# A change to a kernel

A Trainium2 kernel in raw Bass for eight cores. Each change is traced through the code before it is run; then its result is given, and at the end why.

## The inputs

From the reference program:

~~~python
D_MODEL = 2048
BATCH = 4
SEQ = 2048
DEPTH = 1
DEC_BATCH = 128
DEC_SEQ = 4
PAST_LEN = 16384
D_MIX = D_MODEL
D_POOL = D_MIX // 2
D_SSM = D_MIX - D_POOL
POOL_WINDOWS = (2, 4, 8, 16)
N_POOL_GROUPS = len(POOL_WINDOWS)
POOL_GROUP_DIM = D_POOL // N_POOL_GROUPS
POOL_BUF = max(POOL_WINDOWS) - 1
SSM_GROUP_CH = 16
N_SSM_GROUPS = D_SSM // SSM_GROUP_CH
SSM_STATE = 64
N_MEM = 256
N_XHEADS = 4
XHEAD_DIM = D_MODEL // N_XHEADS
D_FF = 5632
CONV_W = 3
CONV_BUF = CONV_W - 1
ALPHA = (2.0 * DEPTH) ** 0.25
BETA = (8.0 * DEPTH) ** -0.25
LN_EPS = 1e-5
~~~

The reference program's inputs, by name, type and shape, before any split over the cores:

~~~text
x_prompt: float32 [4, 2048, 2048]
x_sample: float32 [128, 4, 2048]
mem_prompt: float32 [4, 256, 2048]
state_pool: float32 [1, 128, 15, 1024]
state_ssm_re: float32 [1, 128, 64, 64]
state_ssm_im: float32 [1, 128, 64, 64]
state_conv: float32 [1, 128, 2, 5632]
cache_mem_k: float32 [1, 128, 256, 4, 512]
cache_mem_v: float32 [1, 128, 256, 4, 512]
w_in: float32 [1, 2048, 2048]
w_pool: float32 [1, 4, 256, 256]
pool_scale: float32 [1, 1024]
lambda_re: float32 [1, 64, 64]
lambda_im: float32 [1, 64, 64]
log_step: float32 [1, 64]
b_re: float32 [1, 64, 64, 16]
b_im: float32 [1, 64, 64, 16]
c_re: float32 [1, 64, 16, 64]
c_im: float32 [1, 64, 16, 64]
d_skip: float32 [1, 1024]
w_glu: float32 [1, 1024, 1024]
b_glu: float32 [1, 1024]
w_out: float32 [1, 2048, 2048]
ln1_g: float32 [1, 2048]
ln1_b: float32 [1, 2048]
w_q: float32 [1, 2048, 2048]
w_k: float32 [1, 2048, 2048]
w_v: float32 [1, 2048, 2048]
w_o: float32 [1, 2048, 2048]
ln2_g: float32 [1, 2048]
ln2_b: float32 [1, 2048]
w_gate: float32 [1, 2048, 5632]
w_up: float32 [1, 2048, 5632]
conv_w: float32 [1, 3, 5632]
conv_b: float32 [1, 5632]
w_down: float32 [1, 5632, 2048]
ln3_g: float32 [1, 2048]
ln3_b: float32 [1, 2048]
~~~

## The kernel

This version passes the check below. Parts that the changes do not touch are left out, as marked.

~~~python
import numpy as np
import contextlib
import concourse.bass as bass
import concourse.mybir as mybir
from concourse.bass_utils import run_bass_kernel_spmd
F32 = mybir.dt.float32
BF16 = mybir.dt.bfloat16
AF = mybir.ActivationFunctionType
ALU = mybir.AluOpType
AX = mybir.AxisListType
NCORES = 8
D = 2048
KC = 16
DP = 1024
G = 64
NST = 64
CH = 16
DFF = 5632
FC = 44
# ... lines 20 to 36 left out
NPW = 48
# ... lines 38 to 44 left out
OFF_UUP = 100352
OFF_BT = 104640
# ... lines 47 to 49 left out
OFF_E = 139520
OFF_XOWN = 165888
OFF_XT = 172288
OFF_LNT = 192800
# ... lines 54 to 57 left out
B_BF = 6
class Signals:
# ... lines 60 to 67 left out
    def up(self, name, key, by=1):
        s = self.sem(name)
        self.count[name] += by
        self.table[name, key] = self.count[name]
        return s, by
    def dma(self, name, key):
        return self.up(name, key, 16)
    def at(self, name, key):
        return self.sem(name), (1 if self.known is None else self.known[name, key])
# ... lines 77 to 84 left out
        self.bank, self.before, self.after, self.level, self.turn = [], [], [], {}, 0
# ... lines 86 to 93 left out
def build_program(nc, sig, io):
    def din(name, shape):
        io["ins"][name] = nc.dram_tensor(name, list(shape), F32, kind="ExternalInput").ap()
        return io["ins"][name]
    def dout(name, shape):
        return nc.dram_tensor(name, list(shape), F32, kind="ExternalOutput").ap()
    def sb(name, shape, dt, off):
        nbytes = int(np.prod(shape[1:])) * (2 if dt == BF16 else 4)
        assert off % 32 == 0 and off + nbytes <= SB_END, (name, off, nbytes)
        return nc.alloc_sbuf_tensor_at(name, list(shape), dt, offset=SB_BASE + off).ap()
    xp = din("xp", [8, 128, KC, 128])
    xo = din("xo", [8, 128, KC, 128])
# ... lines 106 to 112 stand in the diff
    ssm_in = {n: din(n, [128, 32]) for n in ("lre", "lim", "lstep")}
    ssm_in.update({n: din(n, [128, 32, CH]) for n in ("bre", "bim", "cre", "cim")})
    mvals = din("mvals", [128, NPW])
    cst_bf = din("cst_bf", [128, 320])
    dskT = din("dskT", [128, G])
    h0_d = din("h0", [128, 2, 32, 16])
    w_glu = din("w_glu", [2, 128, 8, 512])
    b_glu = din("b_glu", [128, 8])
    xr = din("xr", [128, KC, NCOL])
    w_out = din("w_out", [8, 128, KC, 256])
    ones_d = din("ones_bf", [128, 128])
    ln_d = {n: din(n, [128, KC]) for n in ("ln1_g", "ln1_b", "ln2_g", "ln2_b", "ln3_g", "ln3_b")}
    memT = din("memT", [128, KC, NMEM])
    w_k = din("w_k", [8, 128, KC, 256])
    w_v = din("w_v", [8, 128, KC, 256])
    w_q = din("w_q", [8, 128, KC, 256])
    w_o = din("w_o", [8, 128, KC, 256])
    kTs = din("kTs", [16, 128, KC, NMEM])
    vs = din("vs", [16, 128, 2, D])
    w_gate = din("w_gate", [22, 128, KC, 256])
# ... lines 133 to 142 stand in the diff
    p_mem_v = dout("p_mem_v", [2, 128, D])
    p_conv = dout("p_conv", [128, FC, 2])
    s_conv = dout("s_conv", [128, FC, 16, 2])
    yT = dout("yT", [128, KC, NCOL])
    PS = [nc.alloc_psum_tensor("psb%d" % i, [128, 512], F32).ap() for i in range(6)]
    PSBF = [nc.alloc_psum_tensor("psbf%d" % i, [128, 1024], BF16).ap() for i in range(2)]
    Xre = sb("Xre", [128, 32, 8, CH], BF16, 0)
    Xim = sb("Xim", [128, 32, 8, CH], BF16, 8192)
    Yre = sb("Yre", [128, 32, 17, CH], BF16, OFF_Y)
    Yim = sb("YimN", [128, 32, 17, CH], BF16, OFF_Y + 17408)
    A = [sb("A%d" % i, [128, 32, NPW], F32, OFF_Y + 6144 * i) for i in range(4)]
    PWre = sb("PWre", [128, 32, NPW], F32, 51200)
    PWim = sb("PWim", [128, 32, NPW], F32, 57344)
    UT = sb("UT", [128, G, 2, K1], BF16, OFF_UT)
    sm, o = {}, OFF_UT
    for n in ("bre", "bim", "cre", "cim", "BBre", "BBim", "ncim"):
        sm[n] = sb("sm_" + n, [128, 32, CH], F32, o); o += 2048
# ... lines 160 to 162 left out
    UUP = sb("UUP", [128, G, 8, CH], BF16, OFF_UUP)
    UUO = sb("UUO", [128, G, 8, CH], BF16, OFF_UUO)
    XPRE = [sb("XPRE%d" % i, [128, KC, 128], BF16, OFF_UUO + 4096 * i) for i in range(4)]
    WIS = [sb("WIS%d" % i, [128, KC, 512], BF16, OFF_WIS + 16384 * i) for i in range(2)]
    XOWN = sb("XOWN", [128, 8, KC, 128], BF16, OFF_XOWN)
    o = OFF_MISC
    XSH = sb("XSH", [128, KC, 96], BF16, o)
    HB = sb("HB", [128, 9, 2, 32], F32, o); o += 3072
    DSK = sb("DSK", [128, G], F32, o); o += 256
    COEF = sb("COEF", [128, 32, 8], F32, o); o += 1024
    MV = sb("MV", [128, NPW], F32, o); o += 192
    PSC = sb("PSC", [128, 8], F32, o); o += 32
# ... lines 175 to 184 stand in the diff
    L256 = sb("L256", [128, 4, 32], F32, o); o += 512
    BG = sb("BGLU", [128, 8], F32, o); o += 32
# ... lines 187 to 199 stand in the diff
    H0 = sb("H0", [128, 2, 32, 16], F32, o); o += 4096
# ... lines 201 to 206 stand in the diff
    o += 4096
    TMP = [sb("TMP%d" % par, [128, 2, 128], F32, o + 1024 * par) for par in range(2)]
    Z2 = sb("Z2", [MR, 8, 16, 8, CH], BF16, 161792)
# ... lines 210 to 213 left out
    BT = sb("BTt", [128, KC, NCOL], BF16, OFF_BT)
# ... lines 215 to 219 left out
    MT = sb("MT", [128, KC, NMEM], BF16, OFF_BT)
    STG = [sb("STG%d" % i, [128, 256], F32, OFF_BT + 8192 + 2048 * i) for i in range(2)]
# ... lines 222 to 227 left out
    GS = sb("GS", [128, 16, 6], F32, o); o += 384
    AS = sb("AS", [128, 16, 4], F32, o); o += 256
    CW = sb("CW", [128, FC, 4], F32, o); o += 704
    FL = sb("FL", [128, 1], F32, o)
    SCV = sb("SCV", [128, FC, 16, 2], F32, OFF_LNT)
    PCV = sb("PCV", [128, FC, 2], F32, OFF_LNT + 5632)
    SL = sb("SL", [128, NCOL], BF16, OFF_LNT + 5632 + 352)
    UE = [sb("UE%d" % i, [128, NCOL], BF16, OFF_LNT + 8768 + 2208 * i) for i in range(2)]
    ACTG = [sb("ACTG%d" % i, [128, 8, NCOL], BF16, OFF_BT + 17440 * i) for i in range(2)]
# ... lines 237 to 240 left out
    t_us = [tiles.new() for _ in range(2)]
    TR_ORDER = [("p", i) for i in range(8)] + [("o", i) for i in range(8)] + [("s", i) for i in range(2)]
    t_tr = {k: tiles.new(B_BF + i % 2) for i, k in enumerate(TR_ORDER)}
    t_p = {m: (tiles.new(), tiles.new(), tiles.new(drains=2)) for m in range(8)}
# ... lines 245 to 252 left out
        for g2 in (2 * q, 2 * q + 1):
# ... lines 254 to 292 left out
    def n_f(gi):
        return 8 if gi < NGRP - 1 else FC - 8 * (NGRP - 1)
# ... lines 295 to 305 left out
    before = tiles.before
# ... lines 307 to 309 left out
    def full(t):
        return sig.sem("tile_full"), t + 1
# ... lines 312 to 317 left out
        return sig.up("bank%d_drained" % tiles.bank[t], t)
    def drained(t, n=None):
        v = tiles.after[t] if n is None else before[t] + n
# ... lines 321 to 331 stand in the diff
        w_free[key] = last_in.get(slot)
        last_in[slot] = last_tile
        w_view[key] = buf[:, 0:kcw * ncols].rearrange("p (k n) -> p k n", n=ncols)
    for m in range(8):
        plan_load("ip", m, ("ip", m), KC, 128, t_p[m][2])
    j = 0
    for b in range(2):
        plan_load("main", j, ("glu", b), 8, 512, t_glu[4 * b + 3][2]); j += 1
    for b in range(8):
        plan_load("main", j, ("out", b), KC, 256, t_out[2 * b + 1][2]); j += 1
    for b in range(8):
        plan_load("main", j, ("k", b), KC, 256, t_k[2 * b + 1]); j += 1
    for b in range(8):
        plan_load("main", j, ("v", b), KC, 256, t_v[b, 1]); j += 1
    for b in range(8):
        plan_load("main", j, ("q", b), KC, 256, t_q[2 * b + 1][2]); j += 1
    for q in range(16):
        i_last = 36 + 4 * q + 3
        plan_load("main", j, ("sk", q), KC, NMEM, t_s[i_last]); j += 1
        plan_load("main", j, ("sv", q), 2, D, t_o[i_last]); j += 1
    for b in range(8):
        plan_load("main", j, ("wo", b), KC, 256, t_wo[2 * b + 1][2]); j += 1
    last_in["3a"] = last_in["3b"] = last_in[3]
    for b in range(22):
        plan_load("gu", 2 * b, ("g", b), KC, 256, t_g[2 * b + 1][2])
        plan_load("gu", 2 * b + 1, ("u", b), KC, 256, t_up[2 * b + 1][2])
    j = 0
    for gi in range(NGRP):
        for nb in range(8):
            plan_load("dn", j, ("d", gi, nb), n_f(gi), 256, t_dn[gi, 2 * nb + 1][2]); j += 1
# ... lines 362 to 366 left out
    def pe_program(pe):
# ... lines 368 to 380 left out
        for half in range(2):
            t = t_us[half]
# ... lines 383 to 387 left out
        pe.wait_ge(*drained(t_u["o", 1, 7]))
        for src, i in TR_ORDER:
            t = t_tr[src, i]
# ... lines 391 to 398 stand in the diff
            else:
                U = UUP if src == "p" else UUO
# ... lines 401 to 403 left out
        for m in range(8):
            W = w_view["ip", m]
            pe.wait_ge(*w_ready(("ip", m)))
            ta, tb, tc = t_p[m]
            for t in t_p[m]:
# ... lines 409 to 418 left out
        def stage_a1(q):
            for par in range(2):
                pe.wait_ge(*free(t_b[q, par]))
            for gi in range(2):
                g2 = 2 * q + gi
                pe.wait_ge(*sig.at("d4", g2))
                for part, Xt in ((0, Xre), (1, Xim)):
                    for par in range(2):
                        ins = pe.matmul(out=bank(t_b[q, par])[:, gi * 256:(gi + 1) * 256], lhsT=sc_view(Xt[prow[par], g2, :, :]),
                                        rhs=D4[g2 % 4][prow[par], 4 * part:4 * part + 4, :].rearrange("p a n -> p (a n)"),
# ... lines 429 to 447 left out
        for i in (("o", 6), ("o", 7), ("s", 0), ("s", 1)):
            pe.wait_ge(*drained(t_tr[i]))
# ... lines 450 to 453 left out
        pe.wait_ge(*sig.at("wpl", 0))
        for m in range(8):
            g = m // 2
            if m % 2 == 0:
                pe.wait_ge(*sig.at("pt_done", 2 * g + 1))
# ... lines 459 to 466 left out
        def stage_a2(q):
            for par in range(2):
                pe.wait_ge(*free(t_t[q, par]))
            for gi in range(2):
                g2 = 2 * q + gi
# ... lines 472 to 477 left out
        def stage_b2(q):
# ... lines 479 to 485 left out
            for gi in range(2):
                g2 = 2 * q + gi
# ... lines 488 to 655 left out
    def evacuate(eng, is_act, out, src):
        if is_act:
            return eng.activation(out=out, in_=src, func=AF.Copy)
        return eng.tensor_copy(out=out, in_=src)
    def tr_copies(eng, me):
        eng.wait_ge(*sig.at("table_step", "last_y"))
        for n, (src, i) in enumerate(TR_ORDER):
            if (n % 2 == 0) != (me == "act"):
                continue
            t = t_tr[src, i]
# ... lines 666 to 672 left out
    def act_program(act):
# ... lines 674 to 681 left out
        for src, half, s8 in U_ORDER:
# ... lines 683 to 685 left out
            act.activation(out=U[:, 32 * half:32 * half + 32, s8, :], in_=bank(t).rearrange("p (g c) -> p g c", c=CH),
                           func=AF.Copy).then_inc(*drain(t))
        for half in range(2):
            t = t_us[half]
            act.wait_ge(*full(t))
            act.activation(out=UUs4[:, 32 * half:32 * half + 32, :], in_=bank(t)[0:64, :].rearrange("p (g c) -> p g c", c=CH),
                           func=AF.Copy).then_inc(*drain(t))
        tr_copies(act, "act")
        act.wait_ge(*sig.at("e_zero", 1))
        for m in range(8):
            ta, tb, _ = t_p[m]
            e0 = E[m % 2]
# ... lines 698 to 706 stand in the diff
                act.wait_ge(*full(t))
                act.activation(out=BCT[q % 2][par].rearrange("p g t n -> p (g t n)"), in_=bank(t), func=AF.Copy).then_inc(*drain(t))
        bct_copies(0)
        for q in range(16):
            if q + 1 < 16:
                bct_copies(q + 1)
            for g2 in (2 * q, 2 * q + 1):
                t = t_sp[g2]
                act.wait_ge(*full(t))
                act.activation(out=SP[:, g2, :, :], in_=bank(t)[:, 0:2 * K1].rearrange("p (r k) -> p r k", r=2),
                               func=AF.Copy).then_inc(*drain(t))
        act.wait_ge(*sig.at("psc", 0))
        for m in range(8):
            for t, (c0, c1) in zip(t_wp[m], BLOCKS):
                act.wait_ge(*full(t))
                act.activation(out=ABT[:, m, c0:c1], in_=bank(t)[:, 0:c1 - c0], func=AF.Copy, scale=PSC[:, m:m + 1]).then_inc(*drain(t))
        def t_copies(q):
            for par in range(2):
                t = t_t[q, par]
                act.wait_ge(*drained(t, 1))
                act.activation(out=TDO[q % 2][par][:, :, 128:256], in_=bank(t).rearrange("p (g n) -> p g n", g=2)[:, :, 128:256],
                               func=AF.Copy).then_inc(*drain(t))
        t_copies(0)
        for q in range(16):
            if q + 1 < 16:
                t_copies(q + 1)
            for par in range(2):
# ... lines 734 to 736 left out
                act.activation(out=zv, in_=bank(t)[0:MR, :].rearrange("p (g j c) -> p g j c", g=2, c=CH),
                               func=AF.Gelu_apprx_tanh).then_inc(*drain(t))
        for m in range(8):
            t = t_z[m, 0]
            act.wait_ge(*full(t))
            act.activation(out=ZT[:, m, 0:512].rearrange("p (j k) -> p j k", k=64),
                           in_=bank(t)[:, 0:8 * ZR].rearrange("p (j k) -> p j k", k=ZR)[:, :, 1:65], func=AF.Copy).then_inc(*drain(t))
# ... lines 744 to 753 left out
        def layer_norm(i, grid):
# ... lines 755 to 759 left out
            if i == 2:
                act.wait_ge(*sig.at("scv", 0))
                act.wait_ge(*sig.at("pcv", 0))
            inv = 1.0 / D
            for b, (c0, c1) in enumerate(BLOCKS):
# ... lines 765 to 767 left out
                act.activation(out=p1[:, 0:n], in_=p1[:, 0:n], func=AF.Copy, scale=inv).then_inc(*drain(s1[b]))
# ... lines 769 to 773 left out
            for kc in range(KC):
                TMPS = LNT[2] if kc % 2 == 0 else LNT[0]
                act.wait_ge(*drained(s2[2], 2 + kc))
                act.activation(out=RT[:, kc, :], in_=TMPS, func=AF.Identity, scale=GB[i][:, 0, kc:kc + 1],
                               bias=GB[i][:, 1, kc:kc + 1]).then_inc(*sig.up("ln_out_a", (i, kc)))
        act.wait_ge(*full(t_out[15][2]))
        layer_norm(0, t_out)
        for mo in range(16):
            t = t_k[mo]
            act.wait_ge(*full(t))
            act.activation(out=KT[:, mo, :], in_=bank(t)[:, 0:NMEM], func=AF.Copy).then_inc(*drain(t))
        for blk in range(8):
            for mt in range(2):
                t = t_v[blk, mt]
                act.wait_ge(*full(t))
                act.activation(out=VV[:, mt, blk * 256:(blk + 1) * 256], in_=bank(t)[:, 0:256], func=AF.Copy).then_inc(*drain(t))
        act.wait_ge(*sig.at("stg0", 15))
        act.wait_ge(*sig.at("stg1", 15))
        for mo in range(16):
            for t, (c0, c1) in zip(t_q[mo], BLOCKS):
                act.wait_ge(*full(t))
                act.activation(out=QT[:, mo, c0:c1], in_=bank(t)[:, 0:c1 - c0], func=AF.Copy, scale=SCALE).then_inc(*drain(t))
        for i in range(NA + 2):
# ... lines 797 to 804 left out
            if 0 <= i - 2 < NA:
# ... lines 806 to 812 left out
                act.activation(out=dst, in_=bank(t)[:, 0:512].rearrange("p (d k) -> p d k", d=4)[:, :, 0:n],
                               func=AF.Copy).then_inc(*drain(t))
        act.wait_ge(*full(t_wo[15][2]))
        layer_norm(1, t_wo)
        act.wait_ge(*sig.at("ln_out_a", (1, KC - 1)))
# ... lines 818 to 820 left out
        for f in range(FC):
# ... lines 822 to 824 left out
            if f >= 2:
                act.wait_ge(*sig.at("conv_t", (f - 2, "w0")))
            act.activation(out=ge[:, 0:364], in_=bank(ta)[:, 0:364], func=AF.Copy).then_inc(*drain(ta))
            act.wait_ge(*full(tb))
            act.activation(out=ge[:, 364:728], in_=bank(tb)[:, 0:364], func=AF.Copy).then_inc(*drain(tb))
            act.wait_ge(*full(tc))
            act.activation(out=ge[:, 728:C_SMP], in_=bank(tc)[:, 0:C_SMP - 728], func=AF.Copy).then_inc(*drain(tc))
            act.wait_ge(*full(t_up[f][0]))
            if f >= 2:
                act.wait_ge(*sig.at("act_g", f - 2))
            act.activation(out=ue[:, 0:364], in_=bank(t_up[f][0])[:, 0:364], func=AF.Copy).then_inc(*drain(t_up[f][0]))
# ... lines 836 to 842 stand in the diff
                act.wait_ge(*sig.at("silu", (f - 1, 0)))
            act.wait_ge(*sig.at("ge_halo", f))
            act.activation(out=CA, in_=ge[:, 0:C_SMP], func=AF.Identity, scale=w2, bias=bb).then_inc(*sig.up("conv_a", f))
            act.activation(out=AS, in_=GS[:, :, 2:6], func=AF.Identity, scale=w2, bias=bb).then_inc(*sig.up("conv_as", f))
            act.wait_ge(*sig.at("conv_t", (f, "w0")))
# ... lines 848 to 850 left out
            act.wait_ge(*sig.at("conv_t", (f, "s0")))
# ... lines 852 to 855 left out
    def dve_program(dve):
# ... lines 857 to 870 left out
        bi = MV.unsqueeze(1).to_broadcast([128, 32, NPW])
        tt(A[0], bc(sm["th"], NPW), bi, ALU.mult)
        step(tt(A[1], bc(sm["a"], NPW), bi, ALU.mult), "mag")
# ... lines 874 to 899 left out
        t1 = T[0][:, 0:512].rearrange("p (g c) -> p g c", c=CH)
        t2 = T[1][:, 0:512].rearrange("p (g c) -> p g c", c=CH)
        tt(t1, bc(sm["kre"], CH), sm["bre"], ALU.mult)
        step(tt(t2, bc(sm["kim"], CH), sm["bim"], ALU.mult))
        step(tt(sm["BBre"], t1, t2, ALU.subtract))
        tt(t1, bc(sm["kre"], CH), sm["bim"], ALU.mult)
        step(tt(t2, bc(sm["kim"], CH), sm["bre"], ALU.mult))
        step(tt(sm["BBim"], t1, t2, ALU.add))
        step(ts(sm["ncim"], sm["cim"], -1.0, ALU.mult))
        def powers_times(h, ns, i0, pairs, last):
            gs = slice(8 * h, 8 * h + 8)
            v1 = T[0][:, 0:8 * ns * CH].rearrange("p (g s c) -> p g s c", s=ns, c=CH)
            v2 = T[1][:, 0:8 * ns * CH].rearrange("p (g s c) -> p g s c", s=ns, c=CH)
            pre = PWre[:, gs, i0:i0 + ns].unsqueeze(3).to_broadcast([128, 8, ns, CH])
            pim = PWim[:, gs, i0:i0 + ns].unsqueeze(3).to_broadcast([128, 8, ns, CH])
            bs = lambda v: v[:, gs, :].unsqueeze(2).to_broadcast([128, 8, ns, CH])
# ... lines 916 to 924 left out
        for m in range(8):
            _, _, tc = t_p[m]
            nst = m // 2 + 1
            e0, es0 = E[m % 2], Es[m % 2]
            dve.wait_ge(*full(tc))
# ... lines 930 to 936 stand in the diff
            dve.tensor_copy(out=PPS[:, m, :], in_=e0[:, 1:16, 65]).then_inc(*sig.up("pps", m))
# ... lines 938 to 944 stand in the diff
            rw = 1.0 / float(1 << nst)
            dve.wait_ge(*sig.at("sum_" + me, (m, nst - 1, 1)))
            if m == 0:
                dve.wait_ge(*sig.at("invc", 0))
            def sub(out, a, e):
                return dve.scalar_tensor_tensor(out=out, in0=a, scalar=rw, in1=e, op0=ALU.mult, op1=ALU.subtract)
            sub(PT[:, m, 0:896].rearrange("p (s k) -> p s k", k=64), cur[:, 0:14, 2:66], e0[:, 0:14, 2:66])
            sub(PT[:, m, 896:C_SMP].rearrange("p (s k) -> p s k", k=65), cur[:, 14:16, 1:66], e0[:, 14:16, 1:66])
            sub(PT[:, m, C_SMP:NCOL].rearrange("p (i q) -> p q i", q=16), curs[:, :, 15:19], es0[:, :, 15:19])
            tmpc = curs[:, :, 0]
            dve.tensor_tensor(out=tmpc, in0=cur[:, :, 2], in1=INVC[:, m, :], op=ALU.mult).then_inc(*sig.up("first_sum", m))
            dve.wait_ge(*sig.at("first_sum", m))
            dve.tensor_tensor(out=PT[:, m, 0:896:64], in0=tmpc[:, 0:14], in1=e0[:, 0:14, 2], op=ALU.subtract)
            dve.tensor_tensor(out=PT[:, m, 897:C_SMP:65], in0=tmpc[:, 14:16], in1=e0[:, 14:16, 2],
                              op=ALU.subtract).then_inc(*sig.up("pt_done", m))
        for hf in range(2):
# ... lines 961 to 963 left out
            dve.wait_ge(*(sig.at("hb", (0, 8)) if hf else sig.at("pt_done", 7)))
# ... lines 965 to 1038 left out
        def layer_norm(i, grid):
# ... lines 1040 to 1061 left out
            for kc in range(KC):
                TMPS = LNT[2] if kc % 2 == 0 else LNT[0]
                if kc >= 2:
                    dve.wait_ge(*sig.at("ln_out_a", (i, kc - 2)))
# ... lines 1066 to 1110 left out
        def stt(out, in0, sc, in1):
            return dve.scalar_tensor_tensor(out=out, in0=in0, scalar=sc, in1=in1, op0=ALU.mult, op1=ALU.add)
        dve.wait_ge(*sig.at("ln_out_a", (1, KC - 1)))
        dve.wait_ge(*sig.at("cw", 0))
        def conv(gi):
            for f in range(8 * gi, 8 * gi + n_f(gi)):
                tc = t_g[f][2]
                ge, ue = GE[f % 2], UE[f % 2]
                dve.wait_ge(*full(tc))
# ... lines 1120 to 1125 stand in the diff
                for t, (c0, c1) in list(zip(t_up[f], BLOCKS))[1:]:
                    dve.wait_ge(*full(t))
                    dve.tensor_copy(out=ue[:, c0:c1], in_=bank(t)[:, 0:c1 - c0]).then_inc(*drain(t))
# ... lines 1129 to 1135 left out
                stt(ca_end, pair(ge, 832, 65)[:, :, 0:64], w1, ca_end).then_inc(*sig.up("conv_t", (f, "w1")))
                dve.wait_ge(*sig.at("conv_t", (f, "w1")))
                stt(CA[:, 128:896], ge[:, 0:768], w0, CA[:, 128:896])
                ca_two = pair(CA, 0, 64)
# ... lines 1140 to 1146 stand in the diff
                dve.wait_ge(*sig.at("silu", (f, 1)))
                dve.wait_ge(*drained(t_up[f][0]))
                dve.wait_ge(*drained(t_up[f][2]))
# ... lines 1150 to 1167 left out
    def pool_sums(eng, me, m):
        cur, curs, ci = E[m % 2], Es[m % 2], m % 2
        base = 4 if me == "pool" else 2
        for st in range(m // 2 + 1):
            d = 1 << st
            ni = base if ci != base else base + 1
            nx, nxs = E[ni], Es[ni]
            if st:
                eng.wait_ge(*sig.at("sum_" + me, (m, st - 1, 0)))
            eng.tensor_tensor(out=nx[:, d:16, :], in0=cur[:, d:16, :], in1=cur[:, 0:16 - d, :], op=ALU.add)
            eng.tensor_tensor(out=nx[:, 0:d, 1:66], in0=cur[:, 0:d, 1:66], in1=cur[:, 16 - d:16, 0:65],
# ... lines 1179 to 1183 left out
            cur, curs, ci = nx, nxs, ni
# ... lines 1185 to 1211 left out
    def pool_program(pool):
        def load(key, src):
            if w_free[key] is not None:
                pool.wait_ge(*full(w_free[key]))
            pool.dma_start(out=w_view[key], in_=src, max_dma_last_dim=8192).then_inc(*sig.dma(w_slot[key], key))
        tt = lambda out, a, b, op: pool.tensor_tensor(out=out, in0=a, in1=b, op=op)
        pool.dma_start(out=XPRE[0], in_=xp[0], max_dma_last_dim=8192).then_inc(*sig.dma("xp0", 0))
        pool.dma_start(out=WIS[0], in_=w_in_s[0], max_dma_last_dim=8192).then_inc(*sig.dma("wis0", 0))
        for s8 in range(1, 4):
            pool.dma_start(out=XPRE[s8], in_=xp[s8], max_dma_last_dim=8192).then_inc(*sig.dma("xp%d" % s8, s8))
        pool.dma_start(out=WIS[1], in_=w_in_s[1], max_dma_last_dim=8192).then_inc(*sig.dma("wis1", 0))
        pool.dma_start(out=CST, in_=cst_bf).then_inc(*sig.dma("cst", 0))
        pool.dma_start(out=ONES, in_=ones_d).then_inc(*sig.dma("ones", 0))
# ... lines 1225 to 1235 left out
        for s8 in range(4, 8):
            pool.wait_ge(*full(t_u["p", 1, s8 - 4]))
            pool.dma_start(out=XPRE[s8 % 4], in_=xp[s8], max_dma_last_dim=8192).then_inc(*sig.dma("xp%d" % (s8 % 4), s8))
        for s8 in range(8):
            pool.dma_start(out=XOWN[:, s8], in_=xo[s8], max_dma_last_dim=8192).then_inc(*sig.dma("xo%d" % s8, 0))
        pool.dma_start(out=XSH, in_=xsh, max_dma_last_dim=8192).then_inc(*sig.dma("xsh", 0))
        load(("ip", 0), w_in_p[0])
# ... lines 1243 to 1279 stand in the diff
            if g2 >= 4:
# ... lines 1281 to 1286 stand in the diff
            hstep_n[0] += 1
            ins.then_inc(*sig.up("h0_step", k))
            pool.wait_ge(*sig.at("h0_step", k))
# ... lines 1290 to 1302 left out
        hstep(tt(H0, H0, SP[:, :, :, 128:K1].rearrange("p g r k -> p r g k"), ALU.add), "out")
        pool.wait_ge(*sig.at("hb", (1, 8)))
        CP = [t.rearrange("p g k -> p (g k)")[:, 0:480].rearrange("p (g b k) -> p g b k", b=4, k=15) for t in TQ]
# ... lines 1306 to 1313 stand in the diff
        load(("glu", 1), w_glu[1])
        pool.wait_ge(*full(t_z[7, 1]))
        for b in range(8):
            load(("out", b), w_out[b])
# ... lines 1318 to 1331 left out
        pool.dma_start(out=MT, in_=memT, max_dma_last_dim=8192).then_inc(*sig.dma("mem", 0))
        for b in range(8):
            load(("k", b), w_k[b])
        for b in range(8):
            load(("v", b), w_v[b])
        for b in range(8):
            load(("q", b), w_q[b])
        for q in range(16):
            load(("sk", q), kTs[q])
            load(("sv", q), vs[q])
        for b in range(8):
            load(("wo", b), w_o[b])
        layer_norm(1, t_wo)
        pool.wait_ge(*full(t_ln[1][1][2]))
        def gate_up(gi):
            for b in range(4 * gi, 4 * gi + n_f(gi) // 2):
                if b == 0:
                    load(("g", 0), w_gate[0])
                load(("u", b), w_up[b])
                if b + 1 < 22:
                    load(("g", b + 1), w_gate[b + 1])
        def down(gi):
            for nb in range(8):
                load(("d", gi, nb), w_down[gi, nb][:, 0:n_f(gi), :])
# ... lines 1356 to 1361 left out
    def sp_program(sp):
        for n in ("lstep", "lre", "lim"):
            sp.dma_start(out=sm[n], in_=ssm_in[n]).then_inc(*sig.dma("ld_" + n, 0))
        sp.dma_start(out=MV, in_=mvals).then_inc(*sig.dma("mv", 0))
        for n in ("bre", "bim", "cre", "cim"):
            sp.dma_start(out=sm[n], in_=ssm_in[n]).then_inc(*sig.dma("ld_" + n, 0))
        sp.dma_start(out=DSK, in_=dskT).then_inc(*sig.dma("dsk", 0))
        sp.dma_start(out=PSC, in_=pscale).then_inc(*sig.dma("psc", 0))
        sp.dma_start(out=BG, in_=b_glu).then_inc(*sig.dma("bglu", 0))
        for i in range(3):
            sp.dma_start(out=GB[i][:, 0, :], in_=ln_d["ln%d_g" % (i + 1)]).then_inc(*sig.dma("gb%d" % i, 0))
# ... lines 1373 to 1390 stand in the diff
        sp.dma_start(out=H0, in_=h0_d).then_inc(*sig.dma("h0", 0))
        sp.wait_ge(*sig.at("hb", (1, 8)))
        sp.dma_start(out=p_ssm, in_=HB[:, 8, :, :]).then_inc(*sig.dma("p_ssm", 0))
        sp.wait_ge(*sig.at("h0_step", "out"))
        sp.dma_start(out=s_ssm, in_=H0).then_inc(*sig.dma("s_ssm", 0))
        sp.wait_ge(*full(t_y[15, 1]))
        for q in range(4):
            sp.dma_start(out=RT[:, 4 * q:4 * q + 4, :], in_=xr[:, 4 * q:4 * q + 4, :]).then_inc(*sig.dma("xr%d" % q, 0))
        for mo in range(16):
            sp.wait_ge(*drained(t_k[mo]))
            sp.dma_start(out=p_mem_k[mo], in_=STG[mo % 2]).then_inc(*sig.dma("stg%d" % (mo % 2), mo // 2))
        for blk in range(8):
            for mt in range(2):
                sp.wait_ge(*drained(t_v[blk, mt]))
                sp.dma_start(out=p_mem_v[mt, :, blk * 256:(blk + 1) * 256],
                             in_=STG[mt]).then_inc(*sig.dma("stg%d" % mt, 8 + blk))
# ... lines 1407 to 1416 stand in the diff
        sp.dma_start(out=s_conv, in_=SCV).then_inc(*sig.dma("scv", 0))
# ... lines 1418 to 1424 stand in the diff
        def _(e):
            pe_program(e)
# ... lines 1427 to 1438 left out
def _tile_w(w, ncols):
    K, N = w.shape
    return np.ascontiguousarray(w.reshape(K // 128, 128, N // ncols, ncols).transpose(2, 1, 0, 3))
def _fm(v, nch):
    return np.ascontiguousarray(v.reshape(nch, 128).T)
def prep_shared(inp):
    sh = {}
    w_in = inp["w_in"][0]
    sh["w_in_p"] = _tile_w(w_in[:, :DP], 128)
    sh["w_in_s"] = _tile_w(w_in[:, DP:], 512)
    sh["w_pool"] = np.ascontiguousarray(inp["w_pool"][0].reshape(4, 2, 128, 256).transpose(0, 2, 1, 3))
    sh["pscale"] = _fm(inp["pool_scale"][0], 8)
    return sh
def _tokens(x):
    return np.ascontiguousarray(x.reshape(64, 2, 8, KC, 128).transpose(2, 4, 3, 1, 0).reshape(8, 128, KC, 128))
def prep_core(inp, c):
# ... lines 1455 to 1459 left out
    xs = inp["x_sample"][16 * c:16 * c + 16]
    smp = xs.transpose(2, 1, 0).reshape(KC, 128, NSMP)
# ... lines 1462 to 1468 stand in the diff
        for s in range(16):
            invc[:, m, s] = 1.0 / (min(s + 1, w) if half == 0 else w)
    d["invc"] = invc
    return d
def prep_shared_ssm(inp):
    sh = {}
    pl = lambda a: np.ascontiguousarray(a.reshape(32, 2, 64, *a.shape[2:]).transpose(1, 2, 0, *range(3, a.ndim + 1))
                                        .reshape(128, 32, *a.shape[2:]))
    lre, lim = inp["lambda_re"][0], inp["lambda_im"][0]
    sh["lre"], sh["lim"] = pl(lre), pl(lim)
    sh["lstep"] = pl(np.broadcast_to(inp["log_step"][0][:, None], (G, NST)))
# ... lines 1480 to 1482 left out
    mv = np.concatenate([-np.arange(16), np.arange(17), 16 * np.arange(2, 17)]).astype(np.float32)
    sh["mvals"] = np.ascontiguousarray(np.broadcast_to(mv[None], (128, NPW)))
    ident = np.eye(128, dtype=np.float32)
    sidx = np.arange(128) // 16
    mask = (sidx[None, :] >= sidx[:, None]).astype(np.float32)
    i64 = np.concatenate([np.eye(64, dtype=np.float32)] * 2, 0)
    sh["cst_bf"] = np.ascontiguousarray(np.concatenate([ident, mask, i64], 1))
    dsk = inp["d_skip"][0].reshape(G, CH)
    sh["dskT"] = np.ascontiguousarray(np.tile(dsk.T, (8, 1)))
    return sh
def prep_core_ssm(inp, c):
    d = {}
    pl = lambda a: a.reshape(32, 2, 64, 16).transpose(1, 2, 0, 3).reshape(128, 32, 16)
    hre = inp["state_ssm_re"][0, 16 * c:16 * c + 16].transpose(1, 2, 0)
    him = inp["state_ssm_im"][0, 16 * c:16 * c + 16].transpose(1, 2, 0)
    d["h0"] = np.ascontiguousarray(np.stack([pl(hre), pl(him)], 1))
    return d
def prep_shared_rest(inp):
# ... lines 1501 to 1506 left out
    sh["ones_bf"] = np.ones((128, 128), np.float32)
    return sh
def _cols(own, smp, halo):
    F_ = own.shape[1]
    a = own.reshape(64, 16, F_).transpose(1, 0, 2)
    b = smp.transpose(1, 0, 2).reshape(NSMP, F_)
    return np.concatenate([a[0:14].reshape(896, F_), halo[0:1], a[14], halo[1:2], a[15], b], 0).T
def prep_core_rest(inp, c):
# ... lines 1515 to 1517 left out
    halo = xp[NOWN - 2:NOWN] if half == 1 else np.zeros((2, D), np.float32)
    xs = inp["x_sample"][16 * c:16 * c + 16]
    xr = _cols(own, xs, halo)
    d = {"xr": np.ascontiguousarray(xr.reshape(KC, 128, NCOL).transpose(1, 0, 2))}
    return d
def uncols(a):
    a = a.T
    s = np.concatenate([a[0:896].reshape(14, 64, -1), a[None, 897:961], a[None, 962:1026]], 0)
    own = s.transpose(1, 0, 2).reshape(NOWN, -1)
    smp = a[C_SMP:].reshape(4, 16, -1).transpose(1, 0, 2)
# ... lines 1528 to 1533 left out
def prep_core_attn(inp, c):
# ... lines 1535 to 1537 left out
    d["memT"] = np.ascontiguousarray(mem.T.reshape(KC, 128, NMEM).transpose(1, 0, 2))
    ck = inp["cache_mem_k"][0, 16 * c:16 * c + 16].reshape(16, NMEM, D)
    d["kTs"] = np.ascontiguousarray(ck.transpose(0, 2, 1).reshape(16, KC, 128, NMEM).transpose(0, 2, 1, 3))
    cv = inp["cache_mem_v"][0, 16 * c:16 * c + 16].reshape(16, 2, 128, D)
    d["vs"] = np.ascontiguousarray(cv.transpose(0, 2, 1, 3))
    return d
def prep_shared_ffn(inp):
# ... lines 1545 to 1547 left out
    wd = inp["w_down"][0].reshape(FC, 128, 8, 256)
    wdp = np.zeros((NGRP * 8, 128, 8, 256), np.float32)
    wdp[:FC] = wd
    sh["w_down"] = np.ascontiguousarray(wdp.reshape(NGRP, 8, 128, 8, 256).transpose(0, 3, 2, 1, 4))
    cw = np.concatenate([inp["conv_w"][0], inp["conv_b"][0][None]], 0)
    sh["convw"] = np.ascontiguousarray(cw.reshape(4, FC, 128).transpose(2, 1, 0))
    return sh
# ... lines 1555 to 1561 stand in the diff
def build_once(known):
    nc = bass.Bass("TRN2", target_bir_lowering=False)
    io = {"ins": {}}
    with contextlib.ExitStack() as stack:
        sig = Signals(nc, stack, known)
# ... lines 1567 to 1574 left out
def kernel(**inputs):
# ... lines 1576 to 1581 left out
    for c in range(NCORES):
# ... lines 1583 to 1585 left out
        in_maps.append({k: np.ascontiguousarray(v, dtype=np.float32) for k, v in d.items() if k in ins})
    res = run_bass_kernel_spmd(nc, in_maps, core_ids=list(range(NCORES))).results
    B, S = 4, 2048
    y_p = np.zeros((B, S, D), np.float32)
    y_s = np.zeros((128, 4, D), np.float32)
    p_pool = np.zeros((1, B, 15, DP), np.float32)
    p_re = np.zeros((1, B, G, NST), np.float32)
    p_im = np.zeros((1, B, G, NST), np.float32)
    p_conv = np.zeros((1, B, 2, DFF), np.float32)
    p_mk = np.zeros((1, B, NMEM, NH, HD), np.float32)
    p_mv = np.zeros((1, B, NMEM, NH, HD), np.float32)
    s_pool = np.zeros((1, 128, 15, DP), np.float32)
    s_re = np.zeros((1, 128, G, NST), np.float32)
    s_im = np.zeros((1, 128, G, NST), np.float32)
    s_conv = np.zeros((1, 128, 2, DFF), np.float32)
    for c in range(NCORES):
        o = {k: np.asarray(v) for k, v in res[c].items()}
        b, half = c // 2, c % 2
        yT = o["yT"].transpose(1, 0, 2).reshape(D, NCOL)
        own, smp = uncols(yT)
# ... lines 1606 to 1612 stand in the diff
        s_conv[0, qs] = o["s_conv"].transpose(2, 3, 1, 0).reshape(16, 2, DFF)
        if half == 1:
            p_pool[0, b] = o["p_pool"].transpose(2, 1, 0).reshape(15, DP)
            ps_ = o["p_ssm"].reshape(2, 64, 2, 32)
            p_re[0, b] = ps_[:, :, 0].transpose(2, 0, 1).reshape(G, NST)
            p_im[0, b] = ps_[:, :, 1].transpose(2, 0, 1).reshape(G, NST)
            p_conv[0, b] = o["p_conv"].transpose(2, 1, 0).reshape(2, DFF)
            p_mk[0, b] = o["p_mem_kT"].reshape(D, NMEM).T.reshape(NMEM, NH, HD)
            p_mv[0, b] = o["p_mem_v"].reshape(NMEM, D).reshape(NMEM, NH, HD)
    return (y_p, y_s, p_pool, p_re, p_im, p_conv, p_mk, p_mv, s_pool, s_re, s_im, s_conv)
~~~

## The check

Each version is built for the chip and then run in the instruction-level simulator with its race detector on. The run must end, and the outputs must be finite and agree with the reference within bounds. A version can fail by a data race, a semaphore race, a deadlock, NaN or inf, wrong values, a read of memory that it has not written, or a refusal by the build. The simulator fills memory that was never written with NaN and refuses most reads of bytes that still belong to an earlier tile.

## Change 1, to the kernel above

~~~diff
--- before.py
+++ after.py
@@ -106,7 +106,7 @@
     xsh = din("xsh", [128, KC, 96])
     w_in_s = din("w_in_s", [2, 128, KC, 512])
     w_in_p = din("w_in_p", [8, 128, KC, 128])
-    poolT = din("poolT", [8, 128, 16, 15])
+    poolT = din("poolT", [128, 8, 16, 15])
     invc = din("invc", [128, 8, 16])
     w_pool = din("w_pool", [4, 128, 2, 256])
     pscale = din("pscale", [128, 8])
@@ -133,10 +133,10 @@
     w_up = din("w_up", [22, 128, KC, 256])
     w_down = din("w_down", [NGRP, 8, 128, 8, 256])
     convw = din("convw", [128, FC, 4])
-    convT = din("convT", [FC, 128, 16, 2])
+    convT = din("convT", [128, FC, 16, 2])
     flag = din("flag", [128, 1])
     p_pool = dout("p_pool", [128, 8, 15])
-    s_pool = dout("s_pool", [8, 128, 16, 15])
+    s_pool = dout("s_pool", [128, 8, 16, 15])
     p_ssm = dout("p_ssm", [128, 2, 32])
     s_ssm = dout("s_ssm", [128, 2, 32, 16])
     p_mem_k = dout("p_mem_kT", [KC, 128, NMEM])
@@ -175,10 +175,10 @@
     UUs4 = sb("UUs4", [64, G, CH], BF16, o)
     SG = [sb("SG%d" % i, [128, 512], BF16, o + 1024 * i) for i in range(2)]
     D4 = [sb("D4%d" % i, [128, 8, 64], BF16, o + 1024 * i) for i in range(2)]
-    D4 += [sb("D4%d" % i, [128, 8, 64], BF16, 112832 + 1024 * (i - 2)) for i in range(2, 4)]
+    D4 += [sb("D4%d" % i, [128, 8, 64], BF16, OFF_UUP + 1024 * (i - 2)) for i in range(2, 4)]
     o += 2048
     BCT = [[sb("BCT%d%d" % (i, par), [128, 2, 2, 128], BF16, o + 2048 * i + 1024 * par) for par in range(2)] for i in range(2)]
-    WIP = [sb("WIP%d" % i, [128, KC, 128], BF16, (o, 104640, 108736)[i]) for i in range(3)]
+    WIP = [sb("WIP%d" % i, [128, KC, 128], BF16, (o, OFF_BT)[i]) for i in range(2)]
     o += 4096
     PPS = sb("PPS", [128, 8, 15], F32, o); o += 480
     L16 = sb("L16", [128, 4, 32], F32, o); o += 512
@@ -187,13 +187,15 @@
     assert o <= 211072
     CST = sb("CST", [128, 320], BF16, 211072)
     IDB, MASK, I64R = CST[:, 0:128], CST[:, 128:256], CST[:, 256:320]
+    UUsQ = sb("UUsQ", [16, 4, G, CH], BF16, OFF_E)
     UUs = sb("UUs", [16, G, 4, CH], BF16, OFF_E + 2 * 4224)
-    E = [sb("E%d" % i, [128, 16, 66], F32, OFF_E + i * 4224 if i < 4 else 112832 + (i - 4) * 4224) for i in range(6)]
-    o = OFF_E + 4 * 4224
-    Es = [sb("Es%d" % i, [128, 16, 19], F32, o + i * 1216 if i < 4 else 161792 + (i - 4) * 1216) for i in range(6)]
-    INVC = sb("INVC", [128, 8, 16], F32, o + 4 * 1216)
+    o = OFF_BT + 4096
+    PH = sb("PH", [128, 8, 16, 15], F32, o); o += 7680
+    E = [sb("E%d" % i, [128, 16, 66], F32, (OFF_E, OFF_E + 4224, OFF_E + 8448, OFF_E + 12672, o, OFF_UUP)[i]) for i in range(6)]
+    o += 4224
+    Es = [sb("Es%d" % i, [128, 16, 19], F32, OFF_E + 16896 + i * 1216 if i < 5 else o) for i in range(6)]
+    INVC = sb("INVC", [128, 8, 16], F32, OFF_E + 16896 + 5 * 1216)
     PT = sb("PT", [128, 8, NCOL], BF16, OFF_BT + 8 * NCOL * 2)
-    WPL = sb("WPL", [128, 4, 2, 256], BF16, OFF_UUP)
     ABT = sb("ABT", [128, KC, NCOL], BF16, OFF_BT)
     SP = sb("SP", [128, 32, 2, K1], F32, 161792)
     o = OFF_E
@@ -201,6 +203,7 @@
     TQ = [sb("TQ%d" % i, [128, 32, 16], F32, o + 2048 * i) for i in range(3)]; o += 6144
     TS = [sb("TS%d" % i, [128, 2, 16, 8], F32, o + 1024 * i) for i in range(2)]; o += 2048
     CC = [sb("CC%d" % i, [128, 8, 4, 15], F32, o + 1920 * i) for i in range(2)]; o += 3840
+    WPL = sb("WPL", [128, 4, 2, 256], BF16, o)
     o = OFF_BT + 8 * NCOL * 2
     SBF = sb("SBF", [128, 2, 32, MR], BF16, o); o += 10368
     TDO = [[sb("TDO%d%d" % (i, par), [128, 2, 256], BF16, o + 2048 * i + 1024 * par) for par in range(2)] for i in range(2)]
@@ -321,11 +324,11 @@
         return sig.sem("bank%d_drained" % tiles.bank[t]), v
     w_slot, w_free, w_view, last_in = {}, {}, {}, {}
     def plan_load(ring, i, key, kcw, ncols, last_tile):
-        slot = {"main": i % 4, "gu": i % 3, "dn": "3" + "ab"[i % 2], "ip": "p%d" % (i % 3)}[ring]
+        slot = {"main": i % 4, "gu": i % 3, "dn": "3" + "ab"[i % 2], "ip": "p%d" % (i % 2)}[ring]
         if ring == "dn":
             buf = WS[3][:, 2048 * (i % 2):2048 * (i % 2) + 2048]
         elif ring == "ip":
-            buf = WIP[i % 3].rearrange("p k n -> p (k n)")
+            buf = WIP[i % 2].rearrange("p k n -> p (k n)")
         else:
             buf = WS[slot]
         w_slot[key] = "ws%s_loaded" % slot
@@ -391,8 +394,7 @@
             if before[t]:
                 pe.wait_ge(*free(t))
             if src == "s":
-                for q in range(4):
-                    pe.wait_ge(*sig.at("uus%d" % q, 0))
+                pe.wait_ge(*sig.at("uus_turned", 0))
                 for k in range(32):
                     ins = pe.transpose(out=bank(t)[64:128, k * 16:(k + 1) * 16], in_=sc_view(UUs[:, 32 * i + k, :, :]),
                                        identity=IDB[0:16, 0:16])
@@ -698,9 +700,14 @@
             act.wait_ge(*full(ta))
             if m >= 2:
                 act.wait_ge(*sig.at("pt_done", m - 2))
+            else:
+                act.wait_ge(*sig.at("hist", 0))
+            act.activation(out=Es[m % 2][:, :, 0:15], in_=PH[:, m], func=AF.Copy).then_inc(*sig.up("es_hist", m))
             act.activation(out=e0[:, 0:8, 2:66], in_=bank(ta).rearrange("p (s k) -> p s k", k=64), func=AF.Copy).then_inc(*drain(ta))
             act.wait_ge(*full(tb))
             act.activation(out=e0[:, 8:16, 2:66], in_=bank(tb).rearrange("p (s k) -> p s k", k=64), func=AF.Copy).then_inc(*drain(tb))
+            act.wait_ge(*drained(t_p[m][2]))
+            act.activation(out=PH[:, m], in_=Es[m % 2][:, :, 4:19], func=AF.Copy).then_inc(*sig.up("es_rolled", m))
         def bct_copies(q):
             for par in range(2):
                 t = t_b[q, par]
@@ -836,7 +843,7 @@
             act.wait_ge(*drained(tc, 1))
             act.activation(out=ge[:, 896:C_SMP:65], in_=ge[:, 896:C_SMP:65], func=AF.Copy, scale=FL[:, 0:1]).then_inc(*sig.up("ge_halo", f))
             act.activation(out=PCV[:, f, :], in_=ge[:, 960:C_SMP:65], func=AF.Copy).then_inc(*sig.up("pcv_done", f))
-            act.wait_ge(*drained(tc, 2))
+            act.wait_ge(*drained(tc))
             act.activation(out=SCV[:, f, :, :], in_=GS[:, :, 4:6], func=AF.Copy).then_inc(*sig.up("scv_done", f))
             w0, w1, w2, bb = (CW[:, f, jj:jj + 1] for jj in range(4))
             if f >= 1:
@@ -930,7 +937,7 @@
             dve.wait_ge(*sig.at("e_zero", 2))
             if m >= 2:
                 dve.wait_ge(*sig.at("pt_done", m - 2))
-                dve.wait_ge(*sig.at("spool%d" % (m % 2), m - 2))
+                dve.wait_ge(*sig.at("es_rolled", m - 2))
             dve.tensor_copy(out=e0[:, :, 0:2], in_=bank(tc)[:, 64:96].rearrange("p (s k) -> p s k", k=2)).then_inc(*drain(tc))
             dve.tensor_copy(out=es0[:, :, 15:19], in_=smp_iq(bank(tc)[:, 0:64])).then_inc(*drain(tc))
             dve.wait_ge(*drained(t_p[m][1]))
@@ -938,7 +945,7 @@
             me, base = ("pool", 4) if m in POOL_M else ("dve", 2)
             if me == "dve":
                 dve.wait_ge(*drained(tc))
-                dve.wait_ge(*sig.at("pool_hist%d" % (m % 2), m))
+                dve.wait_ge(*sig.at("es_hist", m))
                 pool_sums(dve, "dve", m)
             ci = base if nst % 2 == 1 else base + 1
             cur, curs = E[ci], Es[ci]
@@ -1120,6 +1127,9 @@
                 dve.wait_ge(*drained(tc, 1))
                 if f >= 1:
                     dve.wait_ge(*sig.at("conv_as", f - 1))
+                if f == 0:
+                    dve.wait_ge(*sig.at("conv_hist", 0))
+                dve.tensor_copy(out=GS[:, :, 0:2], in_=SCV[:, f, :, :])
                 dve.tensor_copy(out=GS[:, :, 2:6], in_=smp_iq(bank(tc)[:, 298:362])).then_inc(*drain(tc))
                 if f >= 2:
                     dve.wait_ge(*sig.at("act_g", f - 2))
@@ -1140,7 +1150,7 @@
                 stt(ca_two, pair(ge, 896, 65)[:, :, 0:64], w0, ca_two)
                 stt(ca_end, pair(ge, 768, 64), w0, ca_end).then_inc(*sig.up("conv_t", (f, "w0")))
                 dve.wait_ge(*sig.at("conv_as", f))
-                dve.wait_ge(*sig.at("conv_hist", f))
+                dve.wait_ge(*drained(tc))
                 stt(AS, GS[:, :, 1:5], w1, AS).then_inc(*sig.up("conv_t", (f, "s1")))
                 dve.wait_ge(*sig.at("conv_t", (f, "s1")))
                 stt(AS, GS[:, :, 0:4], w0, AS).then_inc(*sig.up("conv_t", (f, "s0")))
@@ -1243,37 +1253,36 @@
         pool.wait_ge(*sig.at("table_step", "last_y"))
         pool.memset(UT[:, :, 0, 128:K1], 0.0).then_inc(*sig.up("ut_zero", 0))
         pool.memset(UT[0:64, :, 1, 128:K1], 0.0).then_inc(*sig.up("ut_zero", 1))
-        pool.wait_ge(*full(t_us[1]))
-        for i in (0, 1, 4, 5):
+        for i in range(4):
+            pool.wait_ge(*sig.at("uus%d" % i, 0))
+        pool.tensor_copy(out=UUs, in_=UUsQ.rearrange("p i g c -> p g i c")).then_inc(*sig.up("uus_turned", 0))
+        pool.wait_ge(*sig.at("uus_turned", 0))
+        for i in (0, 1):
             pool.memset(Es[i], 0.0)
         for i in (0, 1):
             ins = pool.memset(E[i], 0.0)
         ins.then_inc(*sig.up("e_zero", 1))
-        pool.wait_ge(*full(t_tr["p", 7]))
+        pool.wait_ge(*full(t_tr["o", 7]))
         load(("ip", 1), w_in_p[1])
-        load(("ip", 2), w_in_p[2])
-        pool.dma_start(out=WPL, in_=w_pool.rearrange("b p k n -> p b k n")).then_inc(*sig.dma("wpl", 0))
         pool.wait_ge(*full(t_tr["s", 1]))
-        for i in (2, 3):
+        for i in (2, 3, 4, 5):
             pool.memset(Es[i], 0.0)
         for i in (2, 3, 4, 5):
             ins = pool.memset(E[i], 0.0)
         ins.then_inc(*sig.up("e_zero", 2))
         for m in range(8):
-            if 2 < m + 2 < 8:
-                load(("ip", m + 2), w_in_p[m + 2])
+            if 1 < m + 1 < 8:
+                load(("ip", m + 1), w_in_p[m + 1])
             if m in POOL_M:
                 pool.wait_ge(*sig.at("e_zero", 2))
                 pool.wait_ge(*drained(t_p[m][1]))
                 pool.wait_ge(*drained(t_p[m][2]))
-                pool.wait_ge(*sig.at("pool_hist%d" % (m % 2), m))
+                pool.wait_ge(*sig.at("es_hist", m))
                 if m > 1:
                     pool.wait_ge(*sig.at("pt_done", m - 2))
                 pool_sums(pool, "pool", m)
         pool.wait_ge(*sig.at("l_mats", 0))
         pool.wait_ge(*sig.at("cst", 0))
-        for i in range(4):
-            pool.wait_ge(*sig.at("uus%d" % i, 0))
         for g2 in range(32):
             if g2 == 2:
                 pool.wait_ge(*sig.at("pt_done", POOL_M[-1]))
@@ -1281,6 +1290,10 @@
                 pool.wait_ge(*full(t_b[(g2 - 4) // 2, 1]))
             tt(D4[g2 % 4], COEF[:, g2, :].unsqueeze(2).to_broadcast([128, 8, 64]),
                I64R.unsqueeze(1).to_broadcast([128, 8, 64]), ALU.mult).then_inc(*sig.up("d4", g2))
+            if g2 == 6:
+                pool.wait_ge(*sig.at("pt_done", 7))
+                pool.wait_ge(*sig.at("es_rolled", 7))
+                pool.dma_start(out=WPL, in_=w_pool.rearrange("b p k n -> p b k n")).then_inc(*sig.dma("wpl", 0))
         hstep_n = [0]
         def hstep(ins, key=None):
             k = key or hstep_n[0]
@@ -1306,8 +1319,6 @@
         for gr in range(4):
             states(pool, "pool", 1, CP, gr)
         pool.wait_ge(*sig.at("s_ssm", 0))
-        pool.wait_ge(*sig.at("spool0", 6))
-        pool.wait_ge(*sig.at("spool1", 7))
         pool.wait_ge(*sig.at("sbf_im", 3))
         pool.wait_ge(*sig.at("sbf_re", 3))
         load(("glu", 0), w_glu[0])
@@ -1373,18 +1384,12 @@
             sp.dma_start(out=GB[i][:, 1, :], in_=ln_d["ln%d_b" % (i + 1)]).then_inc(*sig.dma("gb%d" % i, 1))
         sp.wait_ge(*drained(t_us[1]))
         for i in range(4):
-            sp.dma_start(out=UUs[:, :, i, :], in_=UUs4[16 * i:16 * i + 16, :, :]).then_inc(*sig.dma("uus%d" % i, 0))
+            sp.dma_start(out=UUsQ[:, i, :, :], in_=UUs4[16 * i:16 * i + 16, :, :]).then_inc(*sig.dma("uus%d" % i, 0))
         sp.dma_start(out=INVC, in_=invc).then_inc(*sig.dma("invc", 0))
-        sp.wait_ge(*sig.at("e_zero", 1))
-        for m in range(8):
-            es0 = Es[m % 2]
-            if m >= 2:
-                sp.wait_ge(*sig.at("pt_done", m - 2))
-                sp.wait_ge(*sig.at("spool%d" % (m % 2), m - 2))
-            sp.dma_start(out=es0[:, :, 0:15], in_=poolT[m]).then_inc(*sig.dma("pool_hist%d" % (m % 2), m))
-            sp.wait_ge(*sig.at("pool_hist%d" % (m % 2), m))
-            sp.wait_ge(*drained(t_p[m][2]))
-            sp.dma_start(out=s_pool[m], in_=es0[:, :, 4:19]).then_inc(*sig.dma("spool%d" % (m % 2), m))
+        sp.wait_ge(*full(t_tr["o", 7]))
+        sp.dma_start(out=PH, in_=poolT).then_inc(*sig.dma("hist", 0))
+        sp.wait_ge(*sig.at("es_rolled", 7))
+        sp.dma_start(out=s_pool, in_=PH).then_inc(*sig.dma("spool", 0))
         sp.wait_ge(*sig.at("pps", 7))
         sp.dma_start(out=p_pool, in_=PPS).then_inc(*sig.dma("ppool", 0))
         sp.wait_ge(*sig.at("pt_done", 7))
@@ -1407,10 +1412,7 @@
         sp.wait_ge(*sig.at("ln_out_p", (1, KC - 1)))
         sp.dma_start(out=CW, in_=convw).then_inc(*sig.dma("cw", 0))
         sp.dma_start(out=FL, in_=flag).then_inc(*sig.dma("fl", 0))
-        for f in range(FC):
-            if f:
-                sp.wait_ge(*sig.at("conv_t", (f - 1, "s0")))
-            sp.dma_start(out=GS[:, :, 0:2], in_=convT[f]).then_inc(*sig.dma("conv_hist", f))
+        sp.dma_start(out=SCV, in_=convT).then_inc(*sig.dma("conv_hist", 0))
         sp.wait_ge(*sig.at("pcv_done", FC - 1))
         sp.dma_start(out=p_conv, in_=PCV).then_inc(*sig.dma("pcv", 0))
         sp.wait_ge(*sig.at("scv_done", FC - 1))
@@ -1418,7 +1420,7 @@
         for q in range(4):
             sp.wait_ge(*sig.at("ln_out_a", (2, 4 * q + 3)))
             sp.dma_start(out=yT[:, 4 * q:4 * q + 4, :], in_=RT[:, 4 * q:4 * q + 4, :]).then_inc(*sig.dma("yT%d" % q, 0))
-        for n in ("spool0", "spool1", "ppool", "p_ssm", "s_ssm", "stg0", "stg1", "pcv", "scv", "yT0", "yT1", "yT2", "yT3"):
+        for n in ("spool", "ppool", "p_ssm", "s_ssm", "stg0", "stg1", "pcv", "scv", "yT0", "yT1", "yT2", "yT3"):
             sp.wait_ge(*sig.total(n))
     with nc.Block() as block:
         @block.tensor
@@ -1462,7 +1464,7 @@
     halo = pre[NOWN - 32:].reshape(2, 16, D).transpose(2, 1, 0).reshape(KC, 128, 32)
     d["xsh"] = np.ascontiguousarray(np.concatenate([smp, halo], 2).transpose(1, 0, 2))
     sp = inp["state_pool"][0, 16 * c:16 * c + 16]
-    d["poolT"] = np.ascontiguousarray(sp.transpose(2, 0, 1).reshape(8, 128, 16, 15))
+    d["poolT"] = np.ascontiguousarray(sp.transpose(2, 0, 1).reshape(8, 128, 16, 15).transpose(1, 0, 2, 3))
     invc = np.zeros((128, 8, 16), np.float32)
     for m in range(8):
         w = 2 << (m // 2)
@@ -1555,7 +1557,7 @@
 def prep_core_ffn(inp, c):
     d = {}
     sc = inp["state_conv"][0, 16 * c:16 * c + 16]
-    d["convT"] = np.ascontiguousarray(sc.transpose(2, 0, 1).reshape(FC, 128, 16, 2))
+    d["convT"] = np.ascontiguousarray(sc.transpose(2, 0, 1).reshape(FC, 128, 16, 2).transpose(1, 0, 2, 3))
     d["flag"] = np.full((128, 1), float(c % 2), np.float32)
     return d
 _BUILT = {}
@@ -1606,7 +1608,7 @@
         y_p[b, half * NOWN:(half + 1) * NOWN] = own
         y_s[16 * c:16 * c + 16] = smp
         qs = slice(16 * c, 16 * c + 16)
-        s_pool[0, qs] = o["s_pool"].transpose(2, 3, 0, 1).reshape(16, 15, DP)
+        s_pool[0, qs] = o["s_pool"].transpose(2, 3, 1, 0).reshape(16, 15, DP)
         ss = o["s_ssm"].reshape(2, 64, 2, 32, 16)
         s_re[0, qs] = ss[:, :, 0].transpose(3, 2, 0, 1).reshape(16, G, NST)
         s_im[0, qs] = ss[:, :, 1].transpose(3, 2, 0, 1).reshape(16, G, NST)
~~~

### Trace

1. The diff, in order.
- poolT, convT and s_pool become partition-first DRAM tensors.
- D4[2], D4[3] move to OFF_UUP. WIP has two slots, the second at OFF_BT.
- UUsQ, PH are new. E[4], E[5], Es[4], Es[5], INVC and WPL move.
- The "ip" ring goes to modulo 2. PE waits on uus_turned.
- ACT copies PH into Es (es_hist) and rolls Es[4:19] back into PH (es_rolled).
- ACT's SCV copy waits for all drains of tc. DVE waits on es_rolled and es_hist, and copies GS[0:2] from SCV.
- Pool turns UUsQ into UUs, regroups memsets, loads WPL at g2 == 6, and drops the spool0/spool1 waits.
- SP loads PH and SCV once and stores s_pool once from PH. Host layouts follow.

2. Host layouts. `.transpose(1, 0, 2, 3)` turns [8,128,16,15] into [128,8,16,15]; convT likewise gives [128,FC,16,2]. On output, [128,8,16,15] with transpose(2,3,1,0) gives [16,15,8,128], and the reshape gives channel m*128+p. Correct.

3. Byte map. UUP is 100352..116736. WIP[1] is 104640..108736. PH (8*16*15*4 = 7680) is 108736..116416. E[4] is 116416..120640, Es[5] is 120640..121856. PT starts at 104640 + 8*1090*2 = 122080. E[5] and D4[2..3] share 100352. ABT[:, 0:8] is 104640..122080, so it covers WIP[1], PH, E[4] and Es[5].

4. OFF_E region, relative bytes. UUsQ 0..8192 and UUs 8448..16640. Es[0..4] run from 16896 to 22976, INVC from 22976 to 23488, so absolute INVC is 162496..163008. H0 0..4096, TQ to 10240, TS to 12288, CC to 16128, WPL 16128..20224. No overlap among those later ones.

5. Are UUsQ and UUs written before they are read? SP fills UUsQ on uus0..3 after `drained(t_us[1])`. Pool waits for all four, copies `p i g c -> p g i c`, and PE waits on uus_turned. Pool then waits on its own uus_turned before zeroing E[0], E[1] over UUsQ. E[2], E[3] over UUs are zeroed after `full(t_tr["s", 1])`. This closes.

6. Could the PH load or WIP[1] load hit live UUP data? Both wait for `full(t_tr["o", 7])`, which follows the p transposes on PE; matmuls complete in program order by the Trainium skill's TensorE page. Closed. E[4], E[5] and Es[5] are zeroed after the last sample transpose.

7. D4[2] over E[5]: pool waits `pt_done` of POOL_M[-1] at g2 == 2. E[5] belongs to pool sums only (base 4). Closed. WPL waits pt_done 7 and es_rolled 7, which covers E[3] and Es[0..2] beneath it.

8. PH in ACT. m = 0 waits `hist`, copies PH[:,0] into Es[0] 0:15. DVE fills 15:19. Then ACT waits `drained(t_p[m][2])` and copies Es 4:19 to PH[:,0]. Columns 4..14 were written by ACT's own es_hist copy, two activations earlier. Does any wait order that write before this read? The wait concerns DVE's drains; DVE's two copies before those drains wait on e_zero, pt_done and es_rolled of m-2 in the printed lines, and DVE's es_hist wait comes later. So nothing printed orders es_hist(m) before the roll except the queue. The code elsewhere waits on its own signals for such reads (`first_sum`, `ge_halo`). The skill's Vector page also reports a ScalarE accumulator output read stale without a wait, and warns that same-engine read-after-write needs a semaphore. This read is unordered by that standard, though intervening instructions make a stale value unlikely.

9. What frees PH? SP waits es_rolled 7 and issues `sp.dma_start(out=s_pool, in_=PH)` on "spool". The only wait on "spool" is `sig.total(n)` in SP's final loop. The next writer of 108736..116416: ACT's `ABT[:, m, c0:c1]`. Row m = 1 covers 106820..109000, m = 2..4 lie in 109000..115540, m = 5 reaches 117720. ACT waits `psc` and `full(t_wp)` only.

10. Does an indirect path exist? t_wp needs wpl and pt_done; wpl comes from pool after pt_done 7 and es_rolled 7. es_rolled 7 precedes the DMA's issue, not its completion. SP's next DMAs (ppool, H0) do not complete behind it: the DMA page says completion is not FIFO per issuing engine. Pool's removed waits on spool0 and spool1 were not replaced. Left-out unchanged lines cannot name the new key "spool", 0. So the DMA read of PH and ACT's ABT writes have no order, on every schedule.

11. INVC at 162496..163008 also lies under SP[:,0] (161792..162944, at K1 = 144) and SP[:,1]. DVE reads INVC through m = 7. The printed guard on D4 is pt_done of POOL_M[-1]; POOL_M and the PE stage order are left out. The new separate pt_done 7 wait at g2 == 6 suggests POOL_M ends earlier, so this could be a second unordered pair, but it is not settled.

12. WIP with two slots: load ip m+1 waits on the last reader of m-1 through w_free, and PE's `t_p[m][2]` fills without needing pool's later turn. The m-loop loads m+1 before pool's sums of m, so no cycle appears. The g2 == 6 waits follow from DVE and ACT loops that need no later D4. No deadlock.

13. Convolution. SCV loads once, after ln_out_p (1, 15); whether that follows ACT's last read of LNT[0] depends on left-out pool lines. DVE waits conv_hist at f = 0, copies GS[0:2] from SCV[f], then drains tc; ACT overwrites SCV[f] after `drained(tc)`. The s1 step waits the same count before reading GS. Values are right.

14. Weighing: values, shapes and waits for progress hold. The certain fault is the s_pool store from PH against ABT, unordered on any schedule; the Es read on ACT and INVC under SP are further candidates of the same kind, and the Es pair would be met earlier. A race detector is expected to report a data race.

Verdict before the run: it fails with a data race (chance of passing: 8 in 100).

### Result

The version failed with a data race.

~~~text
RaceCondition: Single-core race (core 0)
READ(Es0_115) without proper synchronization with prior op WRITE(Es0_115) which is Activation instruction #48, but this READ is only synchronized with Activation instructions through #46.
Prior Instruction I-15349 : ACT Activation out=[dt.float32@Es0_115_set:[[304, 128], [19, 16], [1, 15]]] in=[dt.float32@PH_108_set:[[1920, 128], [1, 240]], 0, 1, 0] func=ActivationFunctionType.Copy  update:S[es_hist]++1
Current Instruction I-15354 : ACT Activation out=[dt.float32@PH_108_set:[[1920, 128], [1, 240]]] in=[dt.float32@Es0_115_set+4:[[304, 128], [19, 16], [1, 15]], 0, 1, 0] func=ActivationFunctionType.Copy  update:S[es_rolled]++1
~~~

## Trying a fix

Step 8: Activation #48, the roll, reads Es0_115, ordered only through #46; es_hist wrote columns 0..14. ACT must await es_hist. Likewise the next history write awaits es_rolled, ABT awaits spool (steps 9, 10), SP copies await pt_done (step 11), and the SCV load awaits ln_out_a (step 13).

~~~diff
--- before.py
+++ after.py
@@ -701,4 +701,5 @@
             if m >= 2:
                 act.wait_ge(*sig.at("pt_done", m - 2))
+                act.wait_ge(*sig.at("es_rolled", m - 2))
             else:
                 act.wait_ge(*sig.at("hist", 0))
@@ -708,4 +709,5 @@
             act.activation(out=e0[:, 8:16, 2:66], in_=bank(tb).rearrange("p (s k) -> p s k", k=64), func=AF.Copy).then_inc(*drain(tb))
             act.wait_ge(*drained(t_p[m][2]))
+            act.wait_ge(*sig.at("es_hist", m))
             act.activation(out=PH[:, m], in_=Es[m % 2][:, :, 4:19], func=AF.Copy).then_inc(*sig.up("es_rolled", m))
         def bct_copies(q):
@@ -714,4 +716,5 @@
                 act.wait_ge(*full(t))
                 act.activation(out=BCT[q % 2][par].rearrange("p g t n -> p (g t n)"), in_=bank(t), func=AF.Copy).then_inc(*drain(t))
+        act.wait_ge(*sig.at("pt_done", 7))
         bct_copies(0)
         for q in range(16):
@@ -724,4 +727,5 @@
                                func=AF.Copy).then_inc(*drain(t))
         act.wait_ge(*sig.at("psc", 0))
+        act.wait_ge(*sig.at("spool", 0))
         for m in range(8):
             for t, (c0, c1) in zip(t_wp[m], BLOCKS):
@@ -1413,4 +1417,5 @@
         sp.dma_start(out=CW, in_=convw).then_inc(*sig.dma("cw", 0))
         sp.dma_start(out=FL, in_=flag).then_inc(*sig.dma("fl", 0))
+        sp.wait_ge(*sig.at("ln_out_a", (1, KC - 1)))
         sp.dma_start(out=SCV, in_=convT).then_inc(*sig.dma("conv_hist", 0))
         sp.wait_ge(*sig.at("pcv_done", FC - 1))
~~~

Each roll now waits for its own history copy, and the store of PH completes before ABT is written. The wait on pt_done 7 keeps SP off INVC. Every new wait names an increment that needs nothing issued after that wait in the printed code, so a cycle is unlikely. No bytes move. The remaining risk is another pair of accesses in the moved buffers whose guard rests on left-out lines. Chance of passing: 75 in 100.

The patched version passed the check.

The run confirms that the named race is gone; no hunk was tested alone, and the patched version was not run on a chip. The cause miswrites "Activation #48, the roll": #48 is the prior write. The patch cures the fault, but holds the `BCT` and `SP` copies for `pt_done` 7 and the `ABT` copies for the `PH` store. The waits on `pt_done` 7 and `ln_out_a` rest on left-out lines, and the one on `es_rolled` may be more order than needed.

## Why change 1 failed

The message shows the rule: an engine's own program order does not order a read after its write. The roll's wait on the DVE drains of `t_p[m][2]` reached ACT only through #46, short of the history copy, #48, whose columns 4 to 14 of `Es[0]` the roll reads. The Trainium skill's Vector page reports a same-engine read-after-write read stale without a semaphore. Before the change SP stored `Es` after waiting on `pool_hist` and the drains.

The patched version waits on `es_hist` directly before the roll, which is a true order.

On a chip the harm is unclear: that page measured closely following DVE operations and says one intervening DVE operation removed the effect; here two activations intervene on ACT, not run.

The trace in hindsight. The forecast was right. Step 8 found the exact pair and the missing order; step 14 ranked PH against ABT as the certain fault but expected the Es pair to be met earlier, as it was.

Step 8 miscounts: it puts the `es_hist` copy "two activations earlier", but the copies of `ta` and `tb` lie between, so the copy is three activations before the roll.

Step 10 gives too broad a reason for the `H0` load: within one ring a later DMA's write comes after an earlier DMA's read, so completion out of order is not enough to rule that load out. Its conclusion by the printed lines rests on the `ABT` copies having no printed wait that leads back to `h0`.

The failing run did not reach a verdict on PH against ABT (steps 9, 10), INVC under SP (11) or SCV over LNT (13). The patched version adds a wait for each and passed, which does not show that each was needed. By the printed lines PH against ABT had no order. Steps 11 and 13 rested on left-out lines, and those two remain unsettled.

To carry over. When a DMA hop is replaced by two instructions on one compute engine, and the second reads what the first wrote, check that before the second stands a wait that reaches at least through the first, as a wait on the first's own semaphore does, or an explicit drain; and when a wait on a store's semaphore is removed, find what still holds later writers of its source.
